# A change to a kernel

A Trainium2 kernel in Tile. Each change is traced through the code before it is run; then its result is given, and at the end why.

## The inputs

From the reference program:

~~~python
D_MODEL = 1024
BATCH = 1
SEQ = 256
DEPTH = 1
HEAD_DIM = 64
ROPE_DIMS = HEAD_DIM // 4
ROPE_THETA = 500000.0
NORM_EPS = 1e-6
NEG_INF = -1e30
NSA_HEADS = 8
NSA_KV_GROUPS = 2
NSA_Q_PER_KV = NSA_HEADS // NSA_KV_GROUPS
CMP_BLOCK = 32
CMP_STRIDE = 16
CMP_HIDDEN = 256
SLC_BLOCK = 64
SLC_TOPN = 16
FORCE_SCORE = 1e3
WIN = 512
NSA_QBLOCK = 64
DIL_PATTERNS = ((128, 1), (512, 4), (2048, 16))
DIL_GROUPS = len(DIL_PATTERNS)
DIL_HEADS_PER_GROUP = 4
DIL_WIDTH = DIL_HEADS_PER_GROUP * HEAD_DIM
DIL_BLOCK = 128
NSA_Q_COLS = NSA_HEADS * HEAD_DIM
NSA_KV_COLS = NSA_KV_GROUPS * HEAD_DIM
NSA_GATE_COLS = 3 * NSA_HEADS
DIL_COLS = DIL_GROUPS * 3 * DIL_WIDTH
MERGE_COLS = 2 * D_MODEL
IN_COLS = NSA_Q_COLS + 6 * NSA_KV_COLS + NSA_GATE_COLS + DIL_COLS + MERGE_COLS
PEER_HEADS = 8
PEER_NKEYS = 128
PEER_TOPK = 16
PEER_QDIM = 128
PEER_N_EXPERTS = PEER_NKEYS ** 2
PEER_CHUNK = 128
kernel_name = "hybrid_nsa_dilated_peer_block"
_drawn_inputs = setup_inputs
def setup_inputs(seed: int = 0) -> dict:
    key = jax.random.key(seed)
    ks = jax.random.split(key, 24)
    f32 = jnp.float32
    def nrm(k, shape, scale):
        return jax.random.normal(k, shape, f32) * scale
    def gain(k, shape):
        return 1.0 + 0.02 * jax.random.normal(k, shape, f32)
    flat = CMP_BLOCK * HEAD_DIM
    nsa_w = NSA_HEADS * HEAD_DIM
    return {
        "x": nrm(ks[0], (BATCH, SEQ, D_MODEL), 1.0),
        "norm1_g": gain(ks[1], (D_MODEL,)),
        "w_in": nrm(ks[2], (D_MODEL, IN_COLS), D_MODEL ** -0.5),
        "nsa_q_norm": gain(ks[3], (HEAD_DIM,)),
        "nsa_k_norm": gain(ks[4], (3, HEAD_DIM)),
        "cmp_pe_k": nrm(ks[5], (CMP_BLOCK, HEAD_DIM), 0.1),
        "cmp_w1_k": nrm(ks[6], (flat, CMP_HIDDEN), flat ** -0.5),
        "cmp_w2_k": nrm(ks[7], (CMP_HIDDEN, HEAD_DIM), CMP_HIDDEN ** -0.5),
        "cmp_pe_v": nrm(ks[8], (CMP_BLOCK, HEAD_DIM), 0.1),
        "cmp_w1_v": nrm(ks[9], (flat, CMP_HIDDEN), flat ** -0.5),
        "cmp_w2_v": nrm(ks[10], (CMP_HIDDEN, HEAD_DIM), CMP_HIDDEN ** -0.5),
        "dil_q_norm": gain(ks[11], (DIL_GROUPS, HEAD_DIM)),
        "dil_k_norm": gain(ks[12], (DIL_GROUPS, HEAD_DIM)),
        "w_up_nsa": nrm(ks[13], (nsa_w, D_MODEL), nsa_w ** -0.5),
        "w_up_dil": nrm(ks[14], (DIL_WIDTH, D_MODEL), DIL_WIDTH ** -0.5),
        "w_o": nrm(ks[15], (D_MODEL, D_MODEL), D_MODEL ** -0.5),
        "norm2_g": gain(ks[16], (D_MODEL,)),
        "peer_wq": nrm(ks[17], (D_MODEL, PEER_HEADS * PEER_QDIM), D_MODEL ** -0.5),
        "peer_subkeys": nrm(ks[18], (2, PEER_NKEYS, PEER_QDIM // 2), (PEER_QDIM // 2) ** -0.5),
        "peer_u": nrm(ks[19], (PEER_N_EXPERTS, D_MODEL), D_MODEL ** -0.5),
        "peer_v": nrm(ks[20], (PEER_N_EXPERTS, D_MODEL), PEER_HEADS ** -0.5),
    }
def setup_inputs(seed=0):
    import zlib
    import numpy as np
    out = dict(_drawn_inputs(seed))
    spreads = {}
    factors = {'norm1_g': 3.621,
     'nsa_q_norm': 6.065,
     'nsa_k_norm': 7.173,
     'cmp_pe_k': 4.306,
     'dil_q_norm': 6.74,
     'dil_k_norm': 7.067,
     'cmp_pe_v': 6.56,
     'norm2_g': 6.858}
    for name, (base, spread) in spreads.items():
        noise = np.random.default_rng([zlib.crc32(name.encode()), seed]).standard_normal(out[name].shape)
        drawn = base * np.exp(spread * noise) if base else spread * noise
        out[name] = __import__('jax').numpy.asarray(drawn.astype(out[name].dtype))
    for name, factor in factors.items():
        out[name] = (out[name] * factor).astype(out[name].dtype)
    return out
~~~

## The kernel

This version passes the check below. Parts that the changes do not touch are left out, as marked.

~~~python
import numpy as np
from contextlib import ExitStack
import concourse.bass as bass
import concourse.tile as tile
from concourse import mybir
from concourse.masks import make_identity
from concourse._compat import with_exitstack
F32 = mybir.dt.float32
F32R = mybir.dt.float32r
BF16 = mybir.dt.bfloat16
F16 = mybir.dt.float16
I32 = mybir.dt.int32
U32 = mybir.dt.uint32
AF = mybir.ActivationFunctionType
OP = mybir.AluOpType
AX = mybir.AxisListType
PSUM = bass.MemoryType.PSUM
S, D, HD = 256, 1024, 64
KT = D // 128
NT = S // 128
NCMP = (S - 32) // 16 + 1
# ... lines 22 to 24 left out
NH, NK, TOPK = 8, 128, 16
LIMS = (4, 8, 12, 16)
def _runs(lim):
    out = []
    for a in range(lim):
        n = lim // (a + 1)
        if out and out[-1][2] == n:
            out[-1][1] += 1
        else:
            out.append([a, 1, n])
    return out
RUNS = {lim: _runs(lim) for lim in LIMS}
NPAIR = {lim: sum(r * n for _, r, n in RUNS[lim]) for lim in LIMS}
# ... lines 38 to 43 stand in the diff
        self.chains = []
        self.n = 0
    def add(self, gen, prio=0, delay=0.0):
        self.n += 1
        self.chains.append([self.now + delay, prio, self.n, gen])
    def _step(self, c):
        try:
            pe, wait = next(c[3])
        except StopIteration:
            self.chains.remove(c)
            return
        self.now += pe
        c[0] = self.now + wait
    def poll(self):
        while True:
# ... lines 59 to 61 left out
            self._step(min(r, key=lambda c: (c[1], c[2])))
# ... lines 63 to 66 left out
    def drain(self):
        while self.chains:
            self.now = max(self.now, min(c[0] for c in self.chains))
            self.poll()
@with_exitstack
def tile_hybrid_nsa_dilated_peer(ctx, tc, x, win, wgate, consts, gains, gcols, n1g, n2g, pe, w1, w2, wun, wud, wo, wq, subk,
                                 cpos, pu, pv, out):
    nc = tc.nc
    ctx.enter_context(tc.manual_schedule())
    const = ctx.enter_context(tc.tile_pool(name="const", bufs=1))
    keep = ctx.enter_context(tc.tile_pool(name="keep", bufs=1))
    ring = ctx.enter_context(tc.tile_pool(name="ring", bufs=3))
    RAW, GT = 4, 4
    od = Order()
    items = [win[i] for i in range(12)]
    for i in range(8):
# ... lines 83 to 89 stand in the diff
        while st["load"] < min(n, len(items)):
            i = st["load"]
            t = ring.tile([128, 1024], F32, name="raw", bufs=RAW)
            nc.sync.dma_start(t, items[i])
            raws[i] = t
            st["load"] += 1
    def hi_to(n):
        while st["hi"] < min(n, len(items)):
            i = st["hi"]
            load_to(i + 1)
            his[i] = ring.tile([128, 1024], F32R, name="hi", bufs=4)
            nc.scalar.activation(his[i], raws[i], AF.Copy)
            st["hi"] += 1
    def lo_to(n):
        while st["lo"] < min(n, len(items)):
            i = st["lo"]
            hi_to(i + 1)
            lo = ring.tile([128, 1024], F32R, name="lo")
            nc.vector.tensor_tensor(lo, raws.pop(i), his[i], op=OP.subtract)
            parts[i] = (his.pop(i), lo)
            st["lo"] += 1
            load_to(i + 1 + RAW)
    def flush():
        fs, after[:] = list(after), []
        for f in fs:
            f()
    def take(ahead=3):
        i = st["use"]
        st["use"] += 1
        flush()
        hi_to(i + ahead + 1)
        lo_to(i + ahead)
        return parts.pop(i)
    def mm3(ps, s_, m_, first, last):
        nc.tensor.matmul(ps, s_[0], m_[0], start=first, stop=False, skip_group_check=True)
        nc.tensor.matmul(ps, s_[0], m_[1], start=False, stop=False, skip_group_check=True)
        nc.tensor.matmul(ps, s_[1], m_[0], start=False, stop=last, skip_group_check=True)
    def sl(part, a, n):
        return part[0][:, a:a + n], part[1][:, a:a + n]
    psTr = ctx.enter_context(tc.tile_pool(name="psTr", bufs=2, space=PSUM))
    psP = ctx.enter_context(tc.tile_pool(name="psP", bufs=2, space=PSUM))
    qctx = ExitStack()
    psQ = qctx.enter_context(tc.tile_pool(name="psQ", bufs=2, space=PSUM))
    xctx = ExitStack()
    xpool = xctx.enter_context(tc.tile_pool(name="xp", bufs=1))
    x1 = xpool.tile([128, NT, D], F32, name="x1")
    nc.sync.dma_start(x1[:, 0, :], x[0])
    nc.sync.dma_start(x1[:, 1, :], x[1])
    g1 = const.tile([128, KT], F32, name="g1")
    nc.scalar.dma_start(g1, n1g)
    load_to(RAW)
    mctx = ExitStack()
    mconst = mctx.enter_context(tc.tile_pool(name="mconst", bufs=1))
# ... lines 143 to 146 left out
    nc.sync.dma_start(gn, bass.AP(tensor=gains.tensor, offset=gains.offset, ap=[[0, 128], [HD, 10], [1, 16]]))
    gcol = mconst.tile([128, 10], F32, name="gcol")
    nc.sync.dma_start(gcol, gcols)
    wg = mconst.tile([128, KT, 24], F32, name="wg")
# ... lines 151 to 155 left out
    mhalf = const.tile([128, 1], F32, name="mhalf")
    nc.vector.memset(mhalf, -0.5)
    ident = const.tile([128, 128], F32, name="ident")
    make_identity(nc, ident)
# ... lines 160 to 166 left out
    def rms_rstd(pool, ss, n, width, tag):
        p = ss.shape[0]
        m = pool.tile([128, n], F32, name=tag + "m")
        nc.vector.tensor_scalar(m[:p], ss, 1.0 / width, EPS, op0=OP.mult, op1=OP.add)
        r = pool.tile([128, n], F32, name=tag + "r")
        nc.gpsimd.tensor_tensor(r[:p], m[:p], mhalf[:p, 0:1].to_broadcast([p, n]), op=OP.pow)
        return r[:p]
    def norm_T(pool, src, gain, banks_, fill, first, tag):
        dst_h = keep.tile([128, KT, S], F32R, name="T_h")
        dst_l = keep.tile([128, KT, S], F32R, name="T_l")
        dg = pool.tile([128, NT, 128], F32, name="diag", bufs=1)
        ss = pool.tile([128, NT, 2], F32, name="nss")
        m = pool.tile([128, NT, 2], F32, name="nm")
        h = [slice(0, 512), slice(512, 1024)]
        xg = src if banks_ is None else pool.tile([128, NT, D], F32, name="xg", bufs=1)
        for t in range(NT):
            junk = pool.tile([128, D], BF16, name="njunk", bufs=1)
            mt = m[:, t, 0:1]
            if banks_ is None:
                nc.scalar.activation(junk, src[:, t], AF.Square, accum_out=ss[:, t, 0:1])
                nc.vector.tensor_scalar(mt, ss[:, t, 0:1], EPS * D, None, op0=OP.add)
            else:
                for d in range(2):
                    nc.vector.tensor_tensor(src[:, t, h[d]], src[:, t, h[d]], banks_[t][d], op=OP.add)
                    nc.scalar.activation(junk[:, h[d]], src[:, t, h[d]], AF.Square, accum_out=ss[:, t, d:d + 1])
                nc.vector.tensor_tensor(xg[:, t, h[0]], src[:, t, h[0]], gain[:, h[0]], op=OP.mult)
# ... lines 193 to 197 left out
        ps = [pl.tile([128, 2, S], F32, name=nm) for nm, pl in ((tag, first), (tag, first), ("tr", psTr), ("tr", psTr))]
# ... lines 199 to 218 left out
    mix = cx.enter_context(tc.tile_pool(name="mix", bufs=1))
    work = cx.enter_context(tc.tile_pool(name="work", bufs=2))
    warm = psTr.tile([128, 128], F32, name="tr")
    for _ in range(24):
# ... lines 223 to 228 left out
    tok = lambda T, k, t: (T[0][:, k, t * 128:(t + 1) * 128], T[1][:, k, t * 128:(t + 1) * 128])
# ... lines 230 to 287 left out
    def blocks(p):
        for kv in range(2):
            xp = work.tile([128, 16, 2, NCMP], F32, name="xp", bufs=1)
            for g in range(2):
                for l2 in range(2):
                    rows = slice(g * 64, g * 64 + 64)
                    v = p[rows, kv, l2:l2 + 1]
                    src = bass.AP(tensor=v.tensor, offset=v.offset, ap=[list(v.ap[0]), [2, 16], [16, NCMP]])
                    nc.vector.tensor_tensor(xp[l2 * 64:l2 * 64 + 64, :, g, :], src,
                                            pes[rows, kv, l2::2].unsqueeze(2).to_broadcast([64, 16, NCMP]), op=OP.add)
            xs = mix.tile([128, 16, 32 + NG], F32R, name="xs%d" % kv)
# ... lines 299 to 304 left out
    XP = []
    NG, BLK = 2 * NCMP, 4000
    sel = mconst.tile([32 + NG, NG], F32, name="sel")
    nc.gpsimd.tensor_tensor(sel, ident[0:32 + NG, 0:NG], ident[0:32 + NG, 32:32 + NG], op=OP.add)
    def rope(q4, at, bt, nh, np_):
        T = q4.shape[1]
        a = work.tile([128, T, nh, 16], F32, name="ra")
# ... lines 312 to 328 left out
        nc.vector.tensor_tensor(q, s8, r.unsqueeze(2).to_broadcast([128, 8, HD]), op=OP.mult)
# ... lines 330 to 334 left out
        tp = psTr.tile([128, 2, S], F32, name="tr")
# ... lines 336 to 345 left out
    def f_gate():
        p = psP.tile([128, NT, 2, 24], F32, name="pj")
        for t in range(NT):
            for k in range(KT):
# ... lines 350 to 352 left out
                nc.tensor.matmul(p[:, t, 0, :], l, wgs[:, k, 0, :], start=False, stop=(k == KT - 1),
                                 skip_group_check=True)
# ... lines 355 to 363 left out
    def f_cmp():
        p = psQ.tile([32 + NG, 2, 256], F32, name="pv")
        for kv in range(2):
            for q in range(4):
                w = take()
                for l in range(4):
                    lp = q * 4 + l
                    xs = XP[kv][:, lp, :]
# ... lines 372 to 380 left out
        p = psTr.tile([128, 2, 2, NG], F32, name="tr")
# ... lines 382 to 387 left out
        p = psQ.tile([NCMP, 2, 2, HD], F32, name="pv")
# ... lines 389 to 404 left out
        tp = psTr.tile([128, NCMP], F32, name="tr")
# ... lines 406 to 414 left out
    def stats(key, nh):
        if key not in stat:
            stat[key] = tuple(mix.tile([128, nh], F32, name="%s_%s_%d" % ((n,) + key)) for n in ("mx", "nm", "den"))
# ... lines 418 to 421 left out
    class Unit:
        def __init__(u, key, t, heads, nh, need, qf, kf, vf, masks, fin, cmp_=False):
            u.key, u.t, u.heads, u.nh, u.need = key, t, heads, nh, need
            u.qf, u.kf, u.vf, u.masks, u.fin, u.cmp = qf, kf, vf, masks, fin, cmp_
# ... lines 426 to 430 left out
                sp = psQ.tile([128, n, NCMP], F32, name="S")
# ... lines 432 to 442 left out
            sp = psQ.tile([128, n, nk * 128], F32, name="S")
# ... lines 444 to 462 left out
                tp = psTr.tile([NCMP, n, 128], F32, name="tr")
# ... lines 464 to 469 left out
            tp = psTr.tile([128, n, nk, 128], F32, name="tr")
# ... lines 471 to 479 left out
        def pv(u):
            if u.key not in banks:
                banks[u.key] = psQ.tile([128, u.nh, HD], F32, name="pv")
# ... lines 483 to 522 left out
    for t in range(NT):
        for br in (1, 2):
            per = 4 // (t + 1)
            for a in range(0, 8, 2 * per):
                for par in range(2):
                    last = a + 2 * per == 8 and par == 1
# ... lines 529 to 542 left out
    def dil_out(t, g, po):
# ... lines 544 to 560 left out
        nc.vector.tensor_reduce(zs, zz.rearrange("p g h -> p h g"), op=OP.add, axis=AX.X)
        nc.vector.reciprocal(zs, zs)
        nc.vector.tensor_tensor(w, w, zs.unsqueeze(1).to_broadcast([128, 3, 4]), op=OP.mult)
        for i in range(3):
            cb = w[:, i, :].unsqueeze(2).to_broadcast([128, 4, HD])
            dst = yD[:, t] if i == 0 else work.tile([128, 4, HD], F32, name="dtmp")
            nc.vector.tensor_tensor(dst, dpo[t, i], cb, op=OP.mult)
            if i:
                nc.vector.tensor_tensor(yD[:, t], yD[:, t], dst, op=OP.add)
    dil_units = []
    for t in range(NT):
        for g in range(3):
            for par in range(2):
                dil_units.append(Unit(
# ... lines 575 to 579 left out
    def q_sink(i):
        def f(tp):
            nc.scalar.activation(qT[:, 2 * i:2 * i + 2, :], tp, AF.Copy, scale=gcol[:, 0:1])
            have.add("qT%d" % i)
        return f
    def k_sink(tp):
        for kind in range(2):
            rows = slice(kind * 64, kind * 64 + 64)
            gc = gcol[rows, 2 + kind:3 + kind]
            nc.scalar.activation(kT[0:64, kind], tp[rows], AF.Copy, scale=gc)
            nc.vector.tensor_scalar(kT[64:128, kind], tp[rows], gc, None, op0=OP.mult)
        have.add("kT")
    def d_sink(dst, g, nm, gid):
        def f(tp):
            nc.scalar.activation(dst[:, g], tp, AF.Copy, scale=gcol[:, gid:gid + 1])
            have.add("%s%d" % (nm, g))
        return f
    def copy_to(dst, nm):
        def f(p):
            nc.scalar.activation(dst, p, AF.Copy)
            have.add(nm)
        return f
    heads = lambda gains_, sink: (lambda p: od.add(c_heads(p, gains_, sink), -1))
    od.fill(f_proj(heads([0], q_sink(0))))
    od.fill(f_proj(heads([0], q_sink(1))))
    after.append(gate_weights)
# ... lines 606 to 609 left out
    od.add(lane(nsa_units + dil_units), 0)
    cmp_ = f_cmp()
    def dil_pieces():
        for g in range(3):
            yield from f_proj(heads([4 + g], d_sink(dqT, g, "dq", 4 + g)))
            yield from f_proj(heads([7 + g], d_sink(dkT, g, "dk", 7 + g)))
            yield from f_proj(copy_to(vD[:, :, g, :], "dv%d" % g))
    def with_cmp_first():
        d = dil_pieces()
        yield next(d)
        yield next(d)
        for i in range(8):
            yield next(cmp_)
            if i == 7:
                next(cmp_, None)
            yield next(d)
        yield from d
# ... lines 627 to 631 left out
    def t_split(srcs, dst, k0, scale=1.0):
        p = psTr.tile([128, 2, S], F32, name="tr")
        for j in range(2):
            for t in range(NT):
                nc.tensor.transpose(p[:, j, t * 128:(t + 1) * 128], srcs(t, j), ident)
        nc.scalar.activation(dst[0][:, k0:k0 + 2, :], p, AF.Copy, scale=scale)
        nc.vector.scalar_tensor_tensor(dst[1][:, k0:k0 + 2, :], p, scale, dst[0][:, k0:k0 + 2, :],
                                       op0=OP.mult, op1=OP.subtract)
    def ysrc(k0):
        def f(t, j):
            k = k0 + j
            v = yN[:, t, 2 * k:2 * k + 2, :] if k < 4 else yD[:, t, 2 * (k - 4):2 * (k - 4) + 2, :]
            return v.rearrange("p h d -> p (h d)")
# ... lines 645 to 648 left out
    def f_up_nsa():
        for c in range(4):
            if c == 3:
                od.drain()
                t_split(ysrc(4), yT, 4)
            w = take()
            p = psP.tile([128, NT, 256], F32, name="pj")
            for t in range(NT):
                for k in range(4):
                    mm3(p[:, t, :], tok(yT, k, t), sl(w, k * 256, 256), k == 0 and t == 0, k == 3)
            v = sig[:, :, 0, c * 256:(c + 1) * 256]
            after.append(lambda p=p, v=v: nc.vector.scalar_tensor_tensor(v, v, 1.0, p, op0=OP.add, op1=OP.mult))
            yield 2616
    od.fill(f_up_nsa())
    flush()
# ... lines 664 to 671 stand in the diff
        for k in range(2):
            mm3(p, tok(yT, 4 + k, t), sl(w, k * 512, 512), k == 0, k == 1)
        cs = slice(d * 512, (d + 1) * 512)
        v = sig[:, t, 1, cs]
        nc.vector.scalar_tensor_tensor(v, v, 1.0, p, op0=OP.add, op1=OP.mult)
# ... lines 677 to 683 stand in the diff
    for t in range(NT):
        up_dil(0, w, t)
    w = take()
    up_dil(1, w, 0)
    m_split(0)
    up_dil(1, w, 1)
    for k in range(2, KT, 2):
        m_split(k)
        for j in ((0, 1), (2, 3), (4,))[k // 2 - 1]:
            w = take()
            for t in range(NT):
                w_o(j, w, t)
    wl = [take(3 - i) for i in range(3)]
    for t in range(NT):
        for j in range(3):
            w_o(KT - 3 + j, wl[j], t)
    def next_split(t):
# ... lines 701 to 707 stand in the diff
    A1 = big.tile([128, 96, S], F32, name="A1")
    tp_ = ctx.enter_context(tc.tile_pool(name="tp", bufs=2))
    iotah = tp_.tile([128, NK], F16, name="iotah", bufs=1)
    eT = tp_.tile([128, S, 2, 2], F16, name="eT", bufs=1)
    gT = tp_.tile([128, S, 2, 2], F16, name="gT", bufs=1)
    tctx = ExitStack()
    tk = tctx.enter_context(tc.tile_pool(name="tk", bufs=1))
    sub = tk.tile([128, NK], F32, name="sub")
    nc.scalar.dma_start(sub, subk)
    iota = tk.tile([128, 4, NK], F32, name="s", bufs=2)[:, 0, :]
    nc.gpsimd.iota(iota, pattern=[[1, NK]], base=0, channel_multiplier=0, allow_small_or_imprecise_dtypes=True)
    nc.vector.tensor_copy(iotah, iota)
    qs = tk.tile([128, NH, S], F32, name="qs")
    cps = tk.tile([128, cpos.shape[1]], F32, name="cps")
    nc.scalar.dma_start(cps, bass.AP(tensor=cpos.tensor, offset=cpos.offset, ap=[[0, 128], [1, cpos.shape[1]]]))
    A2 = []
    def Ae(e, n, t0=0, t1=S):
        return A1[:, e:e + n, t0:t1] if e < 96 else A2[0][:, e - 96:e - 96 + n, t0:t1]
    def cols_mm(p):
        w = take()
        for k in range(KT):
            mm3(p, sl(w, k * 128, 128), (hn[0][:, k, :], hn[1][:, k, :]), k == 0, k == KT - 1)
    for h in range(0, NH, 2):
        p = psP.tile([128, 2, S], F32, name="pj")
        for j in range(2):
            cols_mm(p[:, j, :])
        nc.scalar.activation(qs[:, h:h + 2, :], p, AF.Copy)
    FMIN = -3.0e38
    def select(t):
        ts_ = slice(t * 128, (t + 1) * 128)
        vals = tk.tile([128, NH, 2, 16], F32, name="vals")
        idx = tk.tile([128, NH, 2, 16], U32, name="idx")
        for h in range(0, NH, 4):
            for c in range(2):
                p = psTr.tile([128, 4, NK], F32, name="tr")
                for j in range(4):
                    nc.tensor.matmul(p[:, j, :], qs[c * 64:c * 64 + 64, h + j, ts_], sub[c * 64:c * 64 + 64, :],
                                     start=True, stop=True)
                s = tk.tile([128, 4, NK], F32, name="s", bufs=2)
                nc.scalar.activation(s, p, AF.Copy)
                yield 0
                g = [(vals[:, h + j, c, :], idx[:, h + j, c, :], s[:, j, :]) for j in range(4)]
                for half in range(2):
# ... lines 751 to 753 left out
                    yield 800
                    for v, i, sv in g:
                        nc.vector.max_index(i[:, a], v[:, a], sv)
                    yield 800
                    if half == 0:
                        for v, i, sv in g:
                            nc.vector.match_replace(out=sv, in_to_replace=v[:, a], in_values=sv, imm_value=FMIN)
                        yield 800
        idf = tk.tile([128, NH, 2, 16], F32, name="idf")
        nc.vector.tensor_copy(idf, idx)
        nc.vector.tensor_scalar(idf[:, :, 0, :], idf[:, :, 0, :], float(NK), None, op0=OP.mult)
        cand = tk.tile([128, NH, NCAND], F32, name="cand")
        codes = []
        def pairs(dst, src, eng, runs):
            o = 0
            for a, na, n in runs:
                eng.tensor_tensor(dst[:, :, o:o + na * n].rearrange("p h (a b) -> p h a b", b=n),
                                  src[:, :, 0, a:a + na].unsqueeze(3).to_broadcast([128, NH, na, n]),
                                  src[:, :, 1, 0:n].unsqueeze(2).to_broadcast([128, NH, na, n]), op=OP.add)
                o += na * n
        pairs(cand, vals, nc.vector, RUNS[16])
        for lim in LIMS:
            code = tk.tile([128, NH, NPAIR[lim]], F32, name="code%d" % lim)
            pairs(code, idf, nc.gpsimd, RUNS[lim])
            codes.append(code)
        yield 1500
        sc = tk.tile([128, NH, 16], F32, name="sc%d" % t)
        ci = tk.tile([128, NH, 16], U32, name="ci")
        for h0 in range(0, NH, 4):
            for half in range(2):
# ... lines 784 to 788 left out
                yield 1000
                if half == 0:
                    for h in range(h0, h0 + 4):
                        nc.vector.match_replace(out=cand[:, h, :], in_to_replace=sc[:, h, a], in_values=cand[:, h, :],
                                                imm_value=FMIN)
                    yield 500
# ... lines 795 to 798 left out
        for i, lim in enumerate(LIMS):
# ... lines 800 to 802 left out
        for job in jobs + [None]:
            if job:
# ... lines 805 to 807 left out
                oh = tk.tile([128, 800], F32, name="oh", bufs=2)[:, :hn_ * 4 * n].rearrange(
                    "p (h k c) -> p h k c", h=hn_, k=4)
                hs = slice(h0, h0 + hn_)
                nc.vector.tensor_tensor(oh, cps[:, o:o + n].unsqueeze(1).unsqueeze(1).to_broadcast(sh),
                                        cf[:, hs, lim - 4:lim].unsqueeze(3).to_broadcast(sh), op=OP.is_equal)
                nc.gpsimd.tensor_tensor(oh, oh, codes[i][:, hs, :].unsqueeze(2).to_broadcast(sh), op=OP.mult)
                yield 60 + hn_ * 4 * n * 1.05
            if prev:
                i, lim, h0, hn_, o_ = prev
                nc.vector.tensor_reduce(ef[:, h0:h0 + hn_, lim - 4:lim], o_, op=OP.add, axis=AX.X)
                yield 60 + hn_ * 4 * NPAIR[lim] * 1.05
            prev = job + (oh,) if job else None
        flat = lambda z: z.rearrange("p h k -> p (h k)")
        ei = tk.tile([128, NH * 16], I32, name="ei")
# ... lines 822 to 828 stand in the diff
        cm = tk.tile([128, NH], F32, name="cm")
        nc.vector.tensor_copy(cm, sc[:, :, 0])
        nc.vector.tensor_tensor(sc, sc, cm.unsqueeze(2).to_broadcast([128, NH, 16]), op=OP.subtract)
        nc.scalar.activation(sc, sc, AF.Exp)
        yield 1500
        den = tk.tile([128, NH], F32, name="den")
        nc.vector.tensor_reduce(den, sc, op=OP.add, axis=AX.X)
        nc.vector.reciprocal(den, den)
        nc.vector.tensor_scalar(den, den, GSCALE, None, op0=OP.mult)
        nc.vector.tensor_tensor(sc, sc, den.unsqueeze(2).to_broadcast([128, NH, 16]), op=OP.mult)
        yield 1200
        g = sc.rearrange("p h k -> p (h k)")
        p = psTr.tile([128, 4, 128], F32, name="tr")
        for j, z in enumerate((e1, e2, g)):
            nc.tensor.transpose(p[:, j, :], z, ident)
        twice = lambda z: z.unsqueeze(2).to_broadcast([128, 128, 2])
        for i in range(2):
            nc.scalar.activation(eT[:, ts_, i, :], twice(p[:, i, :]), AF.Copy)
        nc.scalar.activation(gT[:, ts_, 0, :], twice(p[:, 2, :]), AF.Copy)
        nc.vector.tensor_tensor(gT[:, ts_, 1, :], twice(p[:, 2, :]), gT[:, ts_, 0, :], op=OP.subtract)
        yield 300
    prog = {"T": 0, "C": 0}
    def one_hots(t0):
        o1 = tp_.tile([128, GT, NK], F16, name="oh1", bufs=3)
        eq = tp_.tile([128, GT, NK], F16, name="eq", bufs=1)
        o2 = tp_.tile([128, GT, 2, NK], F16, name="oh2", bufs=3)
        pairs_ = lambda z: z.rearrange("p t (e two) -> p t e two", two=2)
        sh = [128, GT, NK // 2, 2]
        io = iotah.rearrange("p (e two) -> p e two", two=2).unsqueeze(1).to_broadcast(sh)
        for i, o in enumerate((o1, eq)):
            nc.vector.tensor_tensor(pairs_(o), io, eT[:, t0:t0 + GT, i, :].unsqueeze(2).to_broadcast(sh), op=OP.is_equal)
        sh = [128, GT, 2, NK // 2, 2]
# ... lines 861 to 872 stand in the diff
        for lo_, hi_ in ((0, 96), (96, 128)):
            m = min(max(C, lo_), hi_)
            if m > lo_:
                av = Ae(lo_, m - lo_, t0, t0 + GT)
# ... lines 877 to 883 stand in the diff
            nc.scalar.activation(Ae(e, 2, T, S), p[:, :, T:], AF.Gelu_apprx_tanh)
        if T:
            tmp = tp_.tile([128, 2, S], F32, name="w0")
            nc.scalar.activation(tmp[:, :, :T], p[:, :, :T], AF.Gelu_apprx_tanh)
# ... lines 888 to 908 stand in the diff
                gate_evac(t0, p)
            q_ps[:] = ps
            t0 = next(groups, None)
            if t0 is None:
# ... lines 913 to 919 stand in the diff
                try:
                    state["budget"] -= next(sel)
                except StopIteration:
                    state["sel"] = True
                    open_a2()
                    break
        else:
# ... lines 927 to 932 stand in the diff
    for e in range(NK):
        if e % 2 == 0:
            p = psP.tile([128, 2, S], F32, name="pj")
        if e == 96:
            for _ in sel:
                pass
            state["sel"] = True
            open_a2()
        cols_mm(p[:, e % 2, :])
        if e % 2 == 0 and pend is not None:
            u_evac(*pend)
        vector_work()
        if e % 2:
# ... lines 946 to 982 stand in the diff
def _consts():
    p = np.arange(128)[:, None]
    k = np.arange(128)[None, :]
    z = lambda ok: np.where(ok, 0.0, NEG)
    m = [z(k <= p), z(k >= p)]
    for dil in (4, 16):
        m += [z((k <= p) & ((p - k) % dil == 0)), z((p - k) % dil == 0)]
    half = 8
    inv = (np.float32(ROPE_THETA) ** (-(np.arange(half, dtype=np.float32) * np.float32(2.0) / np.float32(16)))).astype(np.float32)
    def tab(pos):
        ang = (pos.astype(np.float32)[:, None] * inv[None, :]).astype(np.float32)
        c, s = np.cos(ang), np.sin(ang)
        return np.concatenate([c, c], 1), np.concatenate([-s, s], 1)
    t0, t1 = tab(np.arange(128)), tab(np.arange(128, 256))
    ce = np.arange(128) * 16 + 31
    tc_ = tab(ce)
    cend = ce[:NCMP]
    tt = np.arange(128)[:, None]
    cm = [z(cend[None, :] <= tt + 128 * t) for t in range(2)]
    cv = [(tt + 128 * t >= 31).astype(np.float32) for t in range(2)]
    return np.ascontiguousarray(np.concatenate(m + [t0[0], t1[0], t0[1], t1[1], tc_[0], tc_[1]] + cm + cv, 1), dtype=np.float32)
def _positions():
    flat = {}
    for a, rows, n in RUNS[16]:
        for r in range(rows):
            for b in range(n):
                flat[a + r, b] = len(flat)
    return np.array([[flat[a + r, b] for lim in LIMS for a, rows, n in RUNS[lim] for r in range(rows)
                      for b in range(n)]], np.float32)
def _prepare(i):
    c = np.ascontiguousarray
# ... lines 1014 to 1016 left out
    for n, k in (("q", 512), ("kc", 128), ("vc", 128), ("ks", 128), ("vs", 128), ("kw", 128), ("vw", 128),
                 ("gate", 24), ("dil", 2304), ("mg", 2048)):
        col[n] = np.arange(o, o + k)
        o += k
    order = np.concatenate([col["q"], col["ks"][:64], col["kw"][:64], col["ks"][64:], col["kw"][64:],
                            col["vs"], col["vw"], col["kc"], col["vc"],
                            col["dil"], col["mg"]])
    def chunks(m, n):
        r = m.shape[0] // 128
        return c(m.reshape(r, 128, n, m.shape[1] // n).transpose(2, 1, 0, 3)).reshape(n, 128, -1)
    def halves(m):
        n = m.shape[0]
        return c(m.reshape(n, 128, 2, 1024).transpose(0, 2, 1, 3)).reshape(2 * n, 128, 1024)
    pe = np.stack([np.concatenate([z.T, z.T], 0) for z in (i["cmp_pe_k"], i["cmp_pe_v"])], 1)
# ... lines 1031 to 1036 stand in the diff
        "win": halves(chunks(w[:, order], 22)),
        "wgate": c(w[:, col["gate"]].reshape(KT, 128, 24).transpose(1, 0, 2)),
        "consts": _consts(),
        "gains": c(gains),
        "gcols": c(np.concatenate([gains.T, gains.T], 0)),
        "n1g": c(i["norm1_g"].reshape(KT, 128).T),
        "n2g": c(i["norm2_g"]),
        "pe": c(pe),
        "w1": c(w1),
        "w2": c(w2),
        "wun": chunks(i["w_up_nsa"], 4),
        "wud": chunks(i["w_up_dil"], 2),
        "wo": i["w_o"].reshape(KT, 128, D),
# ... lines 1050 to 1057 stand in the diff
    import concourse.bacc as _bacc
    from concourse.bass_utils import run_bass_kernel_spmd as _run
    nc = _bacc.Bacc("TRN2", target_bir_lowering=False, num_devices=1)
    data = _prepare({k: np.asarray(v) for k, v in inputs.items()})
    arrays, args = {}, []
    for name in _INS:
        a = np.ascontiguousarray(data[name])
        arrays[f"in_{name}_dram"] = a
        args.append(nc.dram_tensor(f"in_{name}_dram", a.shape, mybir.dt.from_np(a.dtype), kind="ExternalInput").ap())
    args.append(nc.dram_tensor("out_0_dram", (NT, 128, D), F32, kind="ExternalOutput").ap())
    with tile.TileContext(nc) as tc:
        tile_hybrid_nsa_dilated_peer(tc, *args)
    r = _run(nc, [arrays], core_ids=[0])
    return np.asarray(r.results[0]["out_0_dram"]).reshape(1, S, D)
~~~

## The check

Each version is built for the chip and then run in the instruction-level simulator with its race detector on. The run must end, and the outputs must be finite and agree with the reference within bounds. A version can fail by a data race, a semaphore race, a deadlock, NaN or inf, wrong values, a read of memory that it has not written, or a refusal by the build. The simulator fills memory that was never written with NaN and refuses most reads of bytes that still belong to an earlier tile. Tile gives a tile its slot at its first write; tiles of one tag take their slots in the order in which the code first writes them, while other ready work may be reordered; a deadlock over slots is found when the kernel is built.

## Change 1, to the kernel above

~~~diff
--- before.py
+++ after.py
@@ -38,6 +38,11 @@
 OPAIR = {lim: sum(NPAIR[x] for x in LIMS if x < lim) for lim in LIMS}
 NCAND = NPAIR[16]
 GSCALE = 2.0 ** 14
+PRE, POST = 14, 2
+ND = PRE + POST
+NW = NK - ND
+S1, CAP0, CAPC = 17, 70, 93
+KEY, PAD = 32768.0, 16384.0
 class Order:
     def __init__(self):
         self.now = 0.0
@@ -83,7 +88,11 @@
         items += [w1[i], win[12 + i]]
     items += [win[i] for i in range(20, 44)] + [wun[i] for i in range(4)] + [wud[i] for i in range(2)]
     items += [wo[i] for i in range(KT)] + [wq[i] for i in range(NH)]
-    items += [pu[i] for i in range(NK)] + [pv[i] for i in range(NK)]
+    v_col = lambda i: pv[i * 128:(i + 1) * 128]
+    items += [pu[i] for i in range(NK)] + [v_col(i) for i in range(PRE)]
+    dram = ctx.enter_context(tc.tile_pool(name="dram", bufs=1, space=bass.MemoryType.DRAM))
+    x1d = dram.tile([NT, 128, D], F32, name="x1d")
+    ad = dram.tile([NK * 128 + 1, S], F32, name="ad")
     st = {"load": 0, "hi": 0, "lo": 0, "use": 0}
     raws, his, parts, after = {}, {}, {}, []
     def load_to(n):
@@ -664,8 +673,9 @@
     qctx.close()
     g2 = work.tile([128, D], F32, name="g2", bufs=1)
     nc.scalar.dma_start(g2, bass.AP(tensor=n2g.tensor, offset=n2g.offset, ap=[[0, 128], [1, D]]))
-    psV = ctx.enter_context(tc.tile_pool(name="psV", bufs=1, space=PSUM))
-    acc = [[psV.tile([128, 512], F32, name="acc%d%d" % (t, d)) for d in range(2)] for t in range(NT)]
+    octx = ExitStack()
+    psO = octx.enter_context(tc.tile_pool(name="psO", bufs=1, space=PSUM))
+    acc = [[psO.tile([128, 512], F32, name="acc%d%d" % (t, d)) for d in range(2)] for t in range(NT)]
     mT = (keep.tile([128, KT, S], F32R, name="T_h"), keep.tile([128, KT, S], F32R, name="T_l"))
     def up_dil(d, w, t):
         p = psP.tile([128, 512], F32, name="pj")
@@ -677,7 +687,7 @@
         nc.vector.tensor_tensor(sig[:, t, 0, cs], sig[:, t, 0, cs], v, op=OP.add)
     def w_o(k, w, t):
         for d in range(2):
-            mm3(acc[t][d], tok(mT, k, t), sl(w, d * 512, 512), k == 0, False)
+            mm3(acc[t][d], tok(mT, k, t), sl(w, d * 512, 512), k == 0, k == KT - 1)
     def m_split(k):
         t_split(lambda t, j: sig[:, t, 0, (k + j) * 128:(k + j + 1) * 128], mT, k, 0.5)
     w = take()
@@ -701,7 +711,13 @@
         lo_to(st["use"] + min(t, 1) + 1)
         hi_to(st["use"] + 2)
     hn = norm_T(work, x1, g2, acc, next_split, psP, "pj")
+    for t in range(NT):
+        nc.sync.dma_start(x1d[t], x1[:, t, :])
     cx.close()
+    octx.close()
+    gctx = ExitStack()
+    psG = gctx.enter_context(tc.tile_pool(name="psG", bufs=1, space=PSUM))
+    used = psG.tile([128, NT, NK], F32, name="used")
     mctx.close()
     xctx.close()
     big = ctx.enter_context(tc.tile_pool(name="big", bufs=1))
@@ -822,7 +838,9 @@
         nc.vector.tensor_copy(ei, flat(ef))
         ej, e1, e2 = flat(ci).bitcast(I32), flat(cf), flat(ef)
         nc.vector.tensor_scalar(ej, ei, 7, None, op0=OP.logical_shift_right)
+        nc.vector.tensor_tensor(ej, ej, ei, op=OP.add)
         nc.vector.tensor_scalar(ei, ei, NK - 1, None, op0=OP.bitwise_and)
+        nc.vector.tensor_scalar(ej, ej, NK - 1, None, op0=OP.bitwise_and)
         nc.vector.tensor_copy(e1, ej)
         nc.vector.tensor_copy(e2, ei)
         yield 600
@@ -861,12 +879,23 @@
         nc.vector.tensor_tensor(o2.rearrange("p t i (e two) -> p t i e two", two=2), pairs_(eq).unsqueeze(2).to_broadcast(sh),
                                 gT[:, t0:t0 + GT].unsqueeze(3).to_broadcast(sh), op=OP.mult)
         return o1, o2
-    def gate_mm(oh):
-        p = psTr.tile([128, GT, NK], F32, name="tr")
+    def gate_mm(t0, oh):
+        p = psG.tile([128, GT, NK], F32, name="gp", bufs=3)
         for j in range(GT):
             for i in range(2):
                 nc.tensor.matmul(p[:, j, :], oh[0][:, j, :], oh[1][:, j, i, :], start=(i == 0), stop=(i == 1))
+            nc.tensor.matmul(used[:, t0 // 128, :], oh[0][:, j, :], oh[1][:, j, 0, :], start=(t0 == 0 and j == 0),
+                             stop=(t0 == S - GT and j == GT - 1), skip_group_check=True)
         return p
+    writes = []
+    def a_write(e, n, t0, t1):
+        def f():
+            nc.sync.dma_start(ad[e * 128:(e + n) * 128, t0:t1].rearrange("(e p) t -> p e t", p=128), Ae(e, n, t0, t1))
+        writes.append(f)
+    def some_writes(n):
+        fs, writes[:] = writes[:n], writes[n:]
+        for f in fs:
+            f()
     def gate_evac(t0, p):
         pt = p.rearrange("p t e -> p e t")
         C = prog["C"]
@@ -877,7 +906,11 @@
                 nc.vector.scalar_tensor_tensor(av, pt[:, lo_:m, :], 1.0 / GSCALE, av, op0=OP.mult, op1=OP.mult)
             if hi_ > m:
                 nc.scalar.activation(Ae(m, hi_ - m, t0, t0 + GT), pt[:, m:hi_, :], AF.Copy, scale=1.0 / GSCALE)
-        prog["T"] = t0 + GT
+        T = prog["T"] = t0 + GT
+        if T % 128 == 0:
+            n = 4 if T < S else 8
+            for e in range(ND, C, n):
+                a_write(e, min(n, C - e), T - 128, T)
     def u_evac(e, p):
         T = prog["T"]
         if T < S:
@@ -888,21 +921,24 @@
             av = Ae(e, 2, 0, T)
             nc.vector.tensor_tensor(av, av, tmp[:, :, :T], op=OP.mult)
         prog["C"] = e + 2
+        if e >= ND and T >= 128:
+            a_write(e, 2, 0, T - T % 128)
     def picks():
         for t in range(NT):
             yield from select(t)
     def open_a2():
         if not A2:
             tctx.close()
-            big2 = ctx.enter_context(tc.tile_pool(name="big2", bufs=1))
+            big2 = bctx.enter_context(tc.tile_pool(name="big2", bufs=1))
             A2.append(big2.tile([128, 32, S], F32, name="A2"))
+    bctx = ExitStack()
     sel = picks()
     state = {"sel": False, "budget": 0.0, "owed": 0.0}
     groups = iter(range(0, S, GT))
     q_oh, q_ps = [], []
     def groups_step(n):
         for _ in range(n):
-            ps = [(t0, gate_mm(oh)) for t0, oh in q_oh[:1]] if len(q_oh) == 2 or state.get("end") else []
+            ps = [(t0, gate_mm(t0, oh)) for t0, oh in q_oh[:1]] if len(q_oh) == 2 or state.get("end") else []
             if ps:
                 q_oh.pop(0)
             for t0, p in q_ps:
@@ -913,7 +949,68 @@
                 state["end"] = True
             else:
                 q_oh.append((t0, one_hots(t0)))
+    idx = {}
+    def lists():
+        fl = tp_.tile([128, NT, NK], F32, name="oh1", bufs=3)
+        nc.vector.tensor_scalar(fl, used, 0.0, None, op0=OP.is_gt)
+        yield 300
+        kk = tp_.tile([128, 2, NK], F32, name="oh1", bufs=3)
+        di = tp_.tile([128, 2, 128], F32, name="oh1", bufs=3)
+        idm = tp_.tile([128, 2, 128], F32, name="eq", bufs=1)
+        nc.gpsimd.iota(idm[:, 0, :], pattern=[[128, 128]], base=-int(PAD), channel_multiplier=1,
+                       allow_small_or_imprecise_dtypes=True)
+        nc.gpsimd.tensor_copy(di, ident.unsqueeze(1).to_broadcast([128, 2, 128]))
+        cols = lambda z: z[:, ND:NK]
+        u0, u1, ids = cols(fl[:, 0, :]), cols(fl[:, 1, :]), cols(idm[:, 0, :])
+        k, s_ = kk[:, 0, :NW], kk[:, 1, :NW]
+        nc.vector.tensor_scalar(k, u0, -2.0, 1.0, op0=OP.mult, op1=OP.add)
+        nc.vector.tensor_tensor(k, k, u1, op=OP.mult)
+        nc.vector.scalar_tensor_tensor(k, u0, 3.0, k, op0=OP.mult, op1=OP.add)
+        yield 550
+        nc.vector.scalar_tensor_tensor(s_, k, 0.5, ids, op0=OP.is_gt, op1=OP.mult)
+        nc.vector.tensor_scalar(k, k, PAD / KEY, KEY, op0=OP.add, op1=OP.mult)
+        nc.vector.tensor_tensor(k, k, s_, op=OP.add)
+        yield 550
+        for level in range(2):
+            for r in range(0, NW, 8):
+                nc.vector.max(s_[:, r:r + 8], k)
+                if r + 8 < NW:
+                    nc.vector.match_replace(out=k, in_to_replace=s_[:, r:r + 8], in_values=k, imm_value=PAD)
+                yield 380
+            if level == 0:
+                p = psTr.tile([128, NW], F32, name="tr")
+                d2 = di.rearrange("p a b -> p (a b)")
+                for j in range(16):
+                    o = (128 - 5 * j) % 128
+                    nc.tensor.matmul(p[:, j:NW:16], d2[:, o:o + 128], s_[:, j:NW:16], start=True, stop=True)
+                nc.scalar.activation(k, p, AF.Copy)
+                yield 1500
+        ei = tp_.tile([128, 4, 128], I32, name="eT", bufs=1)
+        idx["a"], idx["v"] = ei[:, 0, :], ei[:, 1, :]
+        nc.vector.tensor_copy(ei[:, 2, :NW], s_)
+        nc.vector.tensor_scalar(ei[:, 0, :NW], ei[:, 2, :NW], int(KEY) - 1, None, op0=OP.bitwise_and)
+        nc.vector.tensor_scalar(ei[:, 1, :NW], ei[:, 0, :NW], int(PAD) - 1, None, op0=OP.min)
+        yield 550
+        c = fl[:, 0, 0:1]
+        nc.vector.tensor_scalar(c, s_[:, CAPC:CAPC + 1], PAD + 0.5, None, op0=OP.is_gt)
+        nc.vector.scalar_tensor_tensor(c, s_[:, CAP0:CAP0 + 1], 2.0 * KEY, c, op0=OP.is_ge, op1=OP.add)
+        nc.vector.scalar_tensor_tensor(c, s_[:, S1 - 1:S1], 3.0 * KEY, c, op0=OP.is_lt, op1=OP.add)
+        p = psTr.tile([1, 1], F32, name="tr")
+        nc.tensor.matmul(p, c, mhalf, start=True, stop=True)
+        nc.vector.tensor_scalar(ei[0:1, 3, 0:1], p, -0.25, None, op0=OP.is_lt)
+        idx["more"] = ei[0:1, 3, 0:1]
+        yield 300
+    mk = lists()
+    def list_work(ns):
+        state["lists"] = state.get("lists", 0.0) + ns
+        while mk_on and state["lists"] > 0:
+            try:
+                state["lists"] -= next(mk)
+            except StopIteration:
+                mk_on.clear()
+    mk_on = [True]
     def vector_work():
+        some_writes(1)
         if not state["sel"]:
             state["budget"] += SEL_NS
             while state["budget"] > 0:
@@ -927,6 +1024,8 @@
             state["owed"] += RATE
             n = int(state["owed"])
             state["owed"] -= n
+            if state.get("end") and not q_oh and not q_ps:
+                list_work(1200)
             groups_step(n)
     SEL_NS, RATE = 1450, 0.87
     pend = None
@@ -946,37 +1045,122 @@
             pend = (e - 1, p)
     while not (state.get("end") and not q_oh and not q_ps):
         groups_step(1)
+        some_writes(1)
     ws = {}
-    def w_split(c):
+    def w_split(a, key):
         wh = tp_.tile([128, 2, S], F32R, name="w0")
         wl = tp_.tile([128, 2, S], F32R, name="oh2", bufs=3)
-        a = Ae(2 * c, 2)
         nc.scalar.activation(wh, a, AF.Copy)
         nc.vector.tensor_tensor(wl, a, wh, op=OP.subtract)
-        ws[c] = (wh, wl)
-    w_split(0)
+        ws[key] = (wh, wl)
+    w_split(Ae(0, 2), 0)
     u_evac(*pend)
-    def v_mm(e, t, v, d, last):
+    if not idx and state.get("lists") is None:
+        list_work(1)
+    gctx.close()
+    psV = ctx.enter_context(tc.tile_pool(name="psV", bufs=1, space=PSUM))
+    acc = [[psV.tile([128, 512], F32, name="acc%d%d" % (t, d)) for d in range(2)] for t in range(NT)]
+    begun = set()
+    def v_mm(w, j, t, v, d, last=False):
         ts_ = slice(t * 128, (t + 1) * 128)
         for n, (w_, v_) in enumerate(((0, 0), (0, 1), (1, 0))):
-            nc.tensor.matmul(acc[t][d], ws[e // 2][w_][:, e % 2, ts_], v[v_][:, d * 512:(d + 1) * 512],
-                             start=False, stop=last and n == 2, skip_group_check=True)
-    for e in range(0, NK - 2):
-        if e % 2 == 0:
-            w_split(e // 2 + 1)
+            nc.tensor.matmul(acc[t][d], w[w_][:, j, ts_], v[v_][:, d * 512:(d + 1) * 512],
+                             start=(t, d) not in begun, stop=last and n == 2, skip_group_check=True)
+            begun.add((t, d))
+    class Slots:
+        NV = 5
+        def __init__(u, seq, pool, ahead=(4, 3)):
+            u.seq, u.pool, u.ahead = seq, pool, ahead
+            u.n = {"v": 0, "hi": 0, "lo": 0, "w": 0}
+            u.raw, u.a, u.hi, u.part, u.w = {}, {}, {}, {}, {}
+        def gather(u, n):
+            while u.n["v"] < min(n, len(u.seq)):
+                i = u.n["v"]
+                s_ = u.seq[i][0]
+                if i % 2 == 0:
+                    u.a[i // 2] = u.pool.tile([128, 2, S], F32, name="ag", bufs=3)
+                    if i + 1 == len(u.seq):
+                        nc.vector.memset(u.a[i // 2][:, 1, :], 0.0)
+                u.raw[i] = u.pool.tile([128, 1024], F32, name="vg", bufs=u.NV)
+                off = lambda z: bass.IndirectOffsetOnAxis(ap=z[:, s_:s_ + 1], axis=0)
+                nc.gpsimd.indirect_dma_start(out=u.raw[i], out_offset=None, in_=pv, in_offset=off(idx["v"]))
+                nc.gpsimd.indirect_dma_start(out=u.a[i // 2][:, i % 2, :], out_offset=None, in_=ad, in_offset=off(idx["a"]))
+                u.n["v"] += 1
+        def split(u, hi, lo, w):
+            while u.n["w"] < min(w, (len(u.seq) + 1) // 2):
+                c = u.n["w"]
+                w_split(u.a.pop(c), "s")
+                u.w[c] = ws.pop("s")
+                u.n["w"] += 1
+            while u.n["hi"] < min(hi, len(u.seq)):
+                i = u.n["hi"]
+                u.hi[i] = ring.tile([128, 1024], F32R, name="hi", bufs=4)
+                nc.scalar.activation(u.hi[i], u.raw[i], AF.Copy)
+                u.n["hi"] += 1
+            while u.n["lo"] < min(lo, len(u.seq)):
+                i = u.n["lo"]
+                t = ring.tile([128, 1024], F32R, name="lo")
+                nc.vector.tensor_tensor(t, u.raw.pop(i), u.hi[i], op=OP.subtract)
+                u.part[i] = (u.hi.pop(i), t)
+                u.n["lo"] += 1
+                u.gather(min(i + 1 + u.NV, 2 * u.n["w"] + 6))
+        def step(u, i):
+            u.gather(min(i + u.NV, 2 * u.n["w"] + 6))
+            u.split(i + u.ahead[0], i + u.ahead[1], i // 2 + 2)
+            v = u.part.pop(i)
+            for t in u.seq[i][1]:
+                for d in range(2):
+                    v_mm(u.w[i // 2], i % 2, t, v, d)
+        def run(u):
+            for i in range(len(u.seq)):
+                yield u.step(i)
+    one = [(s_, (0,)) for s_ in range(S1)] + [(s_, (1,)) for s_ in range(CAP0, CAPC)]
+    two = [(s_, (0, 1)) for s_ in range(S1, CAP0)]
+    seq = sorted([((i + 0.5) / len(z), z[i]) for z in (one, two) for i in range(len(z))])
+    main = None
+    def open_slots():
+        bctx.close()
+        gat = ctx.enter_context(tc.tile_pool(name="gat", bufs=1))
+        m = Slots([z for _, z in seq], gat)
+        m.gather(5)
+        return m, gat
+    zero = tp_.tile([128, 2, S], F32, name="w0")
+    nc.gpsimd.memset(zero[0:1], 0.0)
+    nc.sync.dma_start(ad[NK * 128:NK * 128 + 1, :], zero[0:1, 0, :])
+    for e in range(PRE):
+        if e % 2 == 0 and e + 2 < PRE:
+            w_split(Ae(e + 2, 2), e // 2 + 1)
+        some_writes(1)
+        list_work(1000)
+        if main is None and not writes and not mk_on:
+            main, gat = open_slots()
         v = take()
         for t in range(NT):
             for d in range(2):
-                v_mm(e, t, v, d, False)
-    v = [take(), take()]
+                v_mm(ws[e // 2], e % 2, t, v, d)
+    if main is None:
+        some_writes(len(writes))
+        list_work(1e9)
+        main, gat = open_slots()
+    for i, _ in enumerate(main.run()):
+        if i == 20:
+            more = nc.values_load(idx["more"], min_val=0, max_val=1,
+                                  skip_runtime_bounds_check_because="a comparison gives 0 or 1")
+    items += [v_col(PRE + i) for i in range(POST)]
+    v = [take(1), take(1)]
     xs = []
     for t in range(NT):
         xs.append(ring.tile([128, 1024], F32, name="raw", bufs=RAW))
-        nc.sync.dma_start(xs[t], x[t])
+        nc.sync.dma_start(xs[t], x1d[t])
+    with tc.If(more > 0, preferred_fallthrough_block=False):
+        rest = [(s_, (1,)) for s_ in range(S1)] + [(s_, (0,)) for s_ in range(CAP0, CAPC)]
+        for _ in Slots(rest + [(s_, (0, 1)) for s_ in range(CAPC, NW)], gat, (2, 1)).run():
+            pass
+    w_split(Ae(PRE, 2), PRE // 2)
     for t in range(NT):
         for d in range(2):
             for i in range(2):
-                v_mm(NK - 2 + i, t, v[i], d, i == 1)
+                v_mm(ws[PRE // 2], i, t, v[i], d, i == 1)
             o = xs[t][:, d * 512:(d + 1) * 512]
             nc.vector.tensor_tensor(o, o, acc[t][d], op=OP.add)
             (nc.sync if d == 0 else nc.scalar).dma_start(out[t, :, d * 512:(d + 1) * 512], o)
@@ -1031,6 +1215,8 @@
     w1 = np.concatenate([z.reshape(4, 4, 128, 256).transpose(0, 2, 1, 3).reshape(4, 128, 1024)
                          for z in (i["cmp_w1_k"], i["cmp_w1_v"])])
     w2 = np.stack([z.reshape(2, 128, HD).transpose(1, 0, 2) for z in (i["cmp_w2_k"], i["cmp_w2_v"])], 1)
+    e2 = np.arange(NK)[:, None]
+    rows = (np.arange(128)[None, :] - e2) % 128 * NK + e2
     gains = np.concatenate([i["nsa_q_norm"][None], i["nsa_k_norm"], i["dil_q_norm"], i["dil_k_norm"]], 0)
     return {
         "x": i["x"].reshape(NT, 128, D),
@@ -1050,8 +1236,8 @@
         "wq": chunks(i["peer_wq"], 8),
         "cpos": _positions(),
         "subk": c(i["peer_subkeys"].transpose(0, 2, 1).reshape(128, NK)),
-        "pu": c(i["peer_u"].reshape(128, NK, KT, 128).transpose(1, 3, 2, 0)).reshape(NK, 128, D),
-        "pv": c(i["peer_v"].reshape(128, NK, D).transpose(1, 0, 2)),
+        "pu": c(i["peer_u"][rows].reshape(NK, 128, KT, 128).transpose(0, 3, 2, 1)).reshape(NK, 128, D),
+        "pv": c(i["peer_v"][rows].reshape(NK * 128, D)),
     }
 _INS = ["x", "win", "wgate", "consts", "gains", "gcols", "n1g", "n2g", "pe", "w1", "w2", "wun", "wud", "wo", "wq", "subk", "cpos", "pu", "pv"]
 def kernel(**inputs):
~~~

### Trace

1. The diff, hunk by hunk.
 - Constants: ND=16, NW=112, S1=17, CAP0=70, CAPC=93, KEY=32768, PAD=16384.
 - `items` ends after 14 `pv` columns. DRAM tiles `x1d` and `ad` (16385 rows of 256 F32) are added.
 - `acc` moves to `psO`; `w_o` stops its group at k=7. `x1` is saved to `x1d`; `psO` closes; `psG` opens with `used`.
 - `ej` becomes (i1+i2)&127.
 - `gate_mm` uses tag "gp" (3 bufs) and accumulates `used`. `a_write` and `some_writes` send A to `ad`.
 - `big2` goes to `bctx`. `lists` reuses tags oh1, eq, eT.
 - The V phase has 14 dense columns, gathered slots, a conditional rest and two dense columns.
 - `pu` and `pv` are reordered by `rows`.

2. PSUM banks. psTr holds 2 and psP 2. psO holds 4 and closes; `used` is 1 KiB, padded to one bank, and gp takes 3, so 8. `gctx.close()` precedes psV's 4. The total never exceeds 8.

3. Does the residual survive the removal of the long accumulation? `norm_T` does `src[:, t, h[d]] = src + banks_` in place, with src=`x1`, so x1 is x plus the attention output when `x1d[t]` is stored, and `xg` is separate. The end adds `xs` from `x1d`. The new `acc` takes `start=(t, d) not in begun`, so each of four banks starts once at e=0, and `last` is set only at i==1 of the last pair. The sums agree.

4. The permutation. `rows[e2,p]` is ((p-e2)%128)*128+e2, so expert (i1,i2) sits at p=(i1+i2)%128. On the device ei=128*i1+i2; ej=i1+ei, masked by 127, equals (i1+i2)%128. The add reads `ei` before its mask, and values stay below 2^24. `pu` becomes (e,d,k,p), the old order with p for i1. `pv` row e*128+p matches `v_col`. Consistent.

5. `used` bits. The only `start` is at t0=0, j=0; the Trainium skill's PSUM page says it clears the bank's bits over the written quadrants (M=128, so all). Half 1 then finds clear bits and overwrites at t0=128. `gp` starts lie in other banks. Gates are positive; a high half that rounds to zero leaves a gate below 2^-25/2^14, which is negligible. The bank is read only when `end` is set and both queues are empty, and `list_work(1)` or an earlier call issues that read before `gctx.close()`.

6. `ad` coverage. Is every (column, token half) for e≥16 written once final? Column evacuated before T=128: gate_evac writes 0:128 in fours, then 128:256 in eights at T=256. Evacuated at T=140: u_evac writes 0:128, and the T=256 pass writes the rest because C includes it. After T=256: 0:256. The last is a_write(126,2,0,256). Steps of 4 or 8 from 16 land on 96, so `Ae` never straddles A1/A2. Deferral is safe because those tokens are final when queued. Row 16384 gets `zero[0:1]`, whose partition 0 is memset first. Rows 0..2047 stay unwritten; do the indices reach them?

7. Keys. `ids`=128*e+p-16384 over columns 16..127. Class k: (u0,u1)=(0,0)→0, (0,1)→1, (1,1)→-1+3=2, (1,0)→3. Key=(k+0.5)*32768+ids = 32768k+id for k>0, and 16384 for k=0. The mask by 32767 gives id≥2048, or 16384, the zero row. `v` is clamped to 16383. So rows 0..2047 are never indexed, and the suspicion ends there. The largest key is below 131072, exact in F32.

8. Sorting. 112=14*8; r=0, 8, ..., 104 fill `s_` fully, and the replacement is skipped at 104. The rotation uses o=0,123,...,53, so `d2[:, o:o+128]` stays within 256. Column stripes j:112:16 have 7 columns each and cover `p`; later starts clear bits, not data. Each slot column sums over partitions, so any permutation is valid while the A and V indices agree, which they do.

9. Overflow coverage. `c` is nonzero where slot 93 is used, slot 70 has class 2 or more, or slot 16 is below class 3. The product with -0.5 gives at most -0.5, and `is_lt` -0.25 gives 1. The rest then covers 0..16 for t=1, 70..92 for t=0 and 93..111 for both. With the main list, no needed pair is missed, and unneeded ones multiply zeros.

10. Slots of reused tags. fl, kk and di are 1024 B, as oh1's [4,128] F16; idm fits eq; `ei` is 2048 B, as eT. fl, di, kk are written first in that order and fill exactly 3 slots, with no later one_hots. `zero` takes w0 after `tmp` while `ws[0]` holds the other slot; ws[1] follows the zero DMA. Even if `zero` waited for e=1's matmuls, these do not need ws[1].

11. The gather ring. Step 0: gather(5) fills a[0..2]; split makes w 0 and 1 from indices 0..3, all issued. lo 0 allows gather 6, reusing vg slot 0 after its last read. Middle i=20: elements up to 23 are needed, 25 issued; limit 2w+6=28. ag: a[3] waits on w_split(0), already issued. Last: 17+23+53=93 is odd, so half 1 of the last pair is memset. hi holds 4, lo 3, w0 2. `gat` needs 5*4+3*2=26 KiB where A2's 32 KiB was freed by `bctx.close()`.

12. The conditional. Two dense parts hold 2 of 4 hi and 2 of 3 lo; ahead (2,1) needs 2 and 1. hi[i+2] waits on matmuls of i, issued earlier. The raw ring holds 2 `xs`. `more` is loaded at i=20 of 93, after `lists` is drained. Could main open early without its index? It opens only when `writes` and `mk_on` are empty, or after both are forced. rest has 59 elements, with a memset again.

13. DRAM ordering. The DMA page says only a completion semaphore orders a read after a write. `ad` and `x1d` are tiles of a DRAM pool, accessed through their own APs, and all writes are coded before the first gather, so RAW tracking covers them. The indirect DMAs come from GpSimd with [128,1] int32 offsets from `ei`, which is legal.

14. Forecast. No fault was found. The riskiest access is the gather from partly written `ad`; it closes by `ids` covering only `ND:NK` together with the zero row written before `open_slots`. Residual risk lies in the conditional block and in how a gather over a partly unwritten tensor is checked.

Verdict before the run: it passes the check (chance of passing: 77 in 100).

### Result

The version deadlocked.

~~~text
DeadlockException: Deadlock detected!
Tile hi_12053 (needed by I-12006, BassTileConditionalBlock from kernel.py::1155) is waiting for a slot of tag 'hi' (without tag= or offset=, a tile's tag is its name) of pool 'ring' (bufs=4); only 2 of that tag's slots are held (by hi_11992, hi_11996), but this control-flow block can't start until as many are free as its body uses.
If the tiles on a line above must be live at the same time, raise bufs= for their tag or give some of them another tag.
  line 1254, in kernel: with tile.TileContext(nc) as tc:
~~~

## Trying a fix

The message says that the `BassTileConditionalBlock` cannot start until tag `hi` has as many free slots as its body uses. `hi` has `bufs=4`, and `hi_11992` and `hi_11996` hold two. Those are likely the two from `v = [take(1), take(1)]`, coded before `tc.If` but last read by the `v_mm` calls after it. The block waits for their release, and their last readers come after the block. The body writes 17 + 23 + 19 = 59 `hi` tiles; step 12's count of two live at once with `ahead` (2, 1) does not set what must be free at entry. The same line holds two of the three `lo` slots, which the body also uses. A repair must hold neither tag across the block. Moving the takes behind it cures both without enlarging the ring; raw loads may stay ahead, since the body uses no `raw`.

~~~diff
--- before.py
+++ after.py
@@ -1148,5 +1148,5 @@
                                   skip_runtime_bounds_check_because="a comparison gives 0 or 1")
     items += [v_col(PRE + i) for i in range(POST)]
-    v = [take(1), take(1)]
+    load_to(len(items))
     xs = []
     for t in range(NT):
@@ -1157,4 +1157,5 @@
         for _ in Slots(rest + [(s_, (0, 1)) for s_ in range(CAPC, NW)], gat, (2, 1)).run():
             pass
+    v = [take(1), take(1)]
     w_split(Ae(PRE, 2), PRE // 2)
     for t in range(NT):
~~~

At the block no `hi` or `lo` tile waits for a later reader: the 14 dense columns and the main list have issued all their matmuls. `vg`, `ag`, `w0` and `oh2` are likewise used up before it. Across the block stand two raw columns and two `xs`, exactly the four `raw` slots, and both takes afterwards find their loads issued. The remaining risk is a later fault that the deadlock hid, in the conditional gathers or the values. Chance of passing: 77 in 100.

The patched version passed the check.

The patched version passed, which bears out that `hi` tiles held across the `tc.If` stopped the build; it was not run on a chip. The patch cures the fault for the check and keeps the conditional block and early raw loads. It gives up splitting the last two columns before the block. Moving the takes freed `lo` too, so no run shows whether `lo` alone would have stopped it. The sentence "A repair must hold neither tag across the block" is too strict: the message also offers another tag for some of the tiles. That was not run.

## Why change 1 failed

The rule that decides the case is that an `If` is scheduled as one discrete unit: outside instructions cannot interleave with its body, and the message adds that its slots must be free before it starts. Before the change no printed line put a runtime `If` between the last takes and their matmuls, so in that straight code a slot could be released just before its next use.

On a chip. The build stops while the instructions are being ordered, so no program exists and nothing reaches a chip.

The trace in hindsight. Step 12 visited the place and closed it with "Two dense parts hold 2 of 4 hi and 2 of 3 lo; ahead (2,1) needs 2 and 1." It assumed that slots recycle inside the block against tiles held outside, as in straight code.

Its "hi[i+2] waits on matmuls of i" holds inside the body: step i+1 allocates hi[i+2], and with two slots it takes the one that step i's matmuls release. It says nothing of the slots that must be free before the block starts.

The cue was in the code: `split` makes a fresh `hi` tile for each element inside the `tc.If`, while `v` straddles the block. That called for asking what the block needs free at its start. That this is more than the live peak is shown only by the message. It cannot be the full count of tiles: the patched version passed with four `hi` slots, although the body writes 59 `hi` tiles. Step 14 listed the conditional block as residual risk without testing it.

Step 11's "25 issued" at i=20 is low: the `lo` loop of step 19 had already called `u.gather(min(27, 28))`, so 27 were issued, which does no harm. The pass of the patched version agrees with the 93-element main list of step 11 and the reused tiles of step 10.

To carry over. When a `tc.If` body allocates from a tag that tiles read after the block also hold, compare the free slots at the block's start with the slots the whole body uses, not with its live peak.
